# A change to a kernel

A Trainium2 kernel in raw Bass. Each change is traced through the code before it is run; then its result is given, and at the end why.

## The inputs

From the reference program:

~~~python
D_MODEL = 1024
BATCH = 1
SEQ = 512
DEPTH = 2
CHUNK = 64
N_MIXERS = 2
N_RWKV = (DEPTH + 1) // 2
N_MLSTM = DEPTH // 2
EPS = 1e-6
NEG = -1e30
RW_HEAD = 64
RW_HEADS = D_MODEL // RW_HEAD
LORA_W = 64
LORA_A = 64
LORA_G = 160
RW_SEGS = (D_MODEL, LORA_W, D_MODEL, D_MODEL, LORA_A, LORA_G)
RW_IN = sum(RW_SEGS)
GN_EPS = 64e-5
ML_HEADS = 8
ML_QK = D_MODEL // 2 // ML_HEADS
ML_V = D_MODEL // ML_HEADS
ML_QKW = 2 * ML_HEADS * ML_QK
ML_VW = ML_HEADS * ML_V
ML_IN = ML_QKW + 2 * ML_VW + 2 * ML_HEADS
CONV_W = 4
GATE_CAP = 15.0
D_FF = -(-(8 * D_MODEL) // (3 * 256)) * 256
N_RET_LAYERS = (DEPTH + 1) // 2
N_MLA_LAYERS = DEPTH // 2
ROPE_BASE = 10000.0
NORM_EPS = 1e-6
RET_HEADS = 4
RET_QK_DIM = D_MODEL // RET_HEADS
RET_V_DIM = 2 * RET_QK_DIM
RET_WIDTH = RET_HEADS * RET_V_DIM
RET_CHUNK = 128
MLA_HEADS = 16
MLA_NOPE = 128
MLA_ROPE = 64
MLA_V = 128
Q_LORA = 3 * D_MODEL // 4
KV_LORA = D_MODEL // 4
MLA_WIDTH = MLA_HEADS * MLA_V
Q_BLOCK = 128
PLE_DIM = 256
def setup_inputs(seed=0):
    out = dict(first_inputs(seed))
    for name, value in second_inputs(seed + 1).items():
        if name != "x":
            out[name + "_2"] = value
    return out
def setup_inputs(seed=0):
    import zlib
    import numpy as np
    out = dict(_drawn_inputs(seed))
    spreads = {}
    factors = {'rw_w2': 8.0,
     'rw_a0': 7.294,
     'rw_k_k': 6.302,
     'rw_k_a': 4.843,
     'rw_gn_w': 5.672,
     'rw_gn_b': 7.45,
     'ml_conv_b': 8.0,
     'ml_b_i': 23.401,
     'ml_hn_w': 4.421,
     'post_norm_g_2': 2.753,
     'ret_gn_g_2': 3.352,
     'mla_q_norm_g_2': 5.86,
     'mla_kv_norm_g_2': 3.603}
    for name, (base, spread) in spreads.items():
        noise = np.random.default_rng([zlib.crc32(name.encode()), seed]).standard_normal(out[name].shape)
        drawn = base * np.exp(spread * noise) if base else spread * noise
        out[name] = __import__('jax').numpy.asarray(drawn.astype(out[name].dtype))
    for name, factor in factors.items():
        out[name] = (out[name] * factor).astype(out[name].dtype)
    return out
~~~

## The kernel

This version passes the check below. Parts that the changes do not touch are left out, as marked.

~~~python
from contextlib import ExitStack
import numpy as np
import concourse.bass as bass
from concourse import mybir
F32 = mybir.dt.float32
F32R = mybir.dt.float32r
I32 = mybir.dt.int32
ALU = mybir.AluOpType
ACT = mybir.ActivationFunctionType
AX_X = mybir.AxisListType.X
P = 128
T = 512
D = 1024
KD = D // P
FF = 2816
# ... lines 16 to 20 left out
SBUF = 229344
# ... lines 22 to 41 left out
        self.sem, self.n = sem, 0
# ... lines 43 to 60 left out
class Chip:
    def __init__(self, nc, ctx, io):
# ... lines 63 to 77 left out
        self.ident = self.keep("ident", [P, P])
# ... lines 79 to 86 left out
        self.bank = [ctx.enter_context(nc.psum_tensor(f"bank{n}", [P, 512], F32)) for n in range(8)]
# ... lines 88 to 144 left out
    def keep_warm(self, pe, n, bank=7):
        for _ in range(n):
            pe.matmul(self.bank[bank][:, 0:P], self.ident[:, :], self.ones[:, :], start=True, stop=True)
# ... lines 148 to 157 left out
    def pe_features(self, pe, b0, u0, n, kt, rhs, before=None, split=None):
# ... lines 159 to 188 left out
        tiles = [(self.pair(u)[j][:, :], slice(j * P, (j + 1) * P)) for j in range(2)]
# ... lines 190 to 200 left out
    def pe_tokens(self, pe, b0, u0, n, kt, lhs, before=None, split=None, between=None):
# ... lines 202 to 236 left out
    def pe_long(self, pe, b0, u0, tiles, halves, kt, rhs, before=None, split=None):
        per = 2 * halves
# ... lines 239 to 273 left out
    def __init__(self, chip, b0, n, offset=None):
# ... lines 275 to 293 left out
    def wait(self, pe, b, i=0):
# ... lines 295 to 299 left out
    def __init__(self, chip, src, dst, tiles, gain, shift=None, bank=4, rstd=None, squares=None,
                 high=None, low=None, rooted=False, summed=False):
# ... lines 302 to 306 left out
        self.c, self.src, self.dst, self.tiles = chip, src, dst, tiles
        self.gain, self.shift, self.bank = gain, shift, chip.bank[bank]
# ... lines 309 to 364 left out
        sem = self.scaled[0] if self.shift or self.high else self.normed[0]
# ... lines 366 to 387 left out
class Step:
    def __init__(self, chip, name, results, tally=None):
        tally = tally or chip.step_tally()
        self.name, self.sem, self.base = name, tally.sem, tally.take(results)
    def of(self, k):
        return self.base + k + 1
# ... lines 394 to 396 left out
        self.sem = tally.sem
# ... lines 398 to 402 left out
        chip.entries[chip.phase] = self
class Tail:
# ... lines 405 to 414 left out
        chip.tail = self
# ... lines 416 to 436 left out
    def tensor(self, pe):
# ... lines 438 to 449 left out
        for j in range(T // P):
            mm = pe.matmul(c.bank[5][:, tok(j)], self.cols[:, j:j + 1].to_broadcast([P, P]), c.ident[:, :],
# ... lines 452 to 484 left out
        chip.entries[chip.phase] = self
# ... lines 486 to 491 left out
class RawTail:
# ... lines 493 to 499 left out
        chip.tail = self
    def next(self):
        return self.c.entries[self.phase + 1]
    def tile_scalar(self, act, n):
        nxt, S = self.next(), len(self.scales)
        self.ready(act, n)
        act.activation(nxt.high(n), self.c.x[:, n, :], ACT.Copy, scale=nxt.gain(n)).then_inc(nxt.rounded.sem, 1)
        for i, scale in enumerate(self.scales):
# ... lines 508 to 512 left out
        nxt, S = self.next(), len(self.scales)
# ... lines 514 to 524 left out
    def sums(self, pe, first):
        S = len(self.scales)
        for i in range(S):
            pe.wait_ge(self.added.sem, self.added.of(S * (KD - 3) + i))
            pe.matmul(self.c.bank[first + i][:, :], self.c.ones[:, :], self.acc[:, i, :], start=True, stop=False)
            pe.wait_ge(self.squared.sem, self.squared.of(S * (KD - 1) + i))
            pe.matmul(self.c.bank[first + i][:, :], self.c.ones[:, :], self.sq[:, i, (KD - 1) % 2, :],
# ... lines 532 to 547 left out
def ada_finish(chip, dve, first, last, biased, one_plus):
    dve.tensor_tensor(chip.mod[:, first:last], chip.mod[:, first:last], chip.v("ada_b")[:, first:last], ALU.add)\
       .then_inc(biased.sem, 1)
    dve.wait_ge(biased.sem, biased.of(0))
    for n in range(KD, 96, 24):
        if first <= n < last:
# ... lines 554 to 560 left out
class Rwkv:
    def __init__(self, chip):
# ... lines 563 to 571 left out
        chip.floor = chip.top
        self.grown, self.kept = PerPair(chip, "grown", 2, named=True), PerPair(chip, "kept", 1, named=True)
        self.keyed, self.s_mm = PerPair(chip, "keyed", 4, named=True), PerPair(chip, "s_mm", 4, named=True)
# ... lines 575 to 577 left out
        self.row_slots = [chip.over("ada_slot", [P, 2, D], F32, chip.ring_offset + 4 * SLOT * n) for n in (1, 3)]
# ... lines 579 to 581 left out
def sum_heads(chip, pe, out, n, products, cols=slice(0, T)):
# ... lines 583 to 585 left out
def spread_heads(chip, pe, out, n, rows):
    g, col = head_group(n), 32 * (n % 4) + 2 * (n // 4)
    for h in range(2):
        mm = pe.matmul(out[h * HEAD:(h + 1) * HEAD, :], chip.ident[g, col + h:col + h + 1].to_broadcast([32, HEAD]),
# ... lines 590 to 602 left out
def key(f, dve, p, keys, keys_free):
# ... lines 604 to 608 left out
    two = keys[:, :, :].rearrange("p (c a) n -> p c (a n)", a=2).rearrange("p c (a n) -> p c a n", n=CHUNK)
# ... lines 610 to 615 left out
def row_weights(chip, t):
    if t < 2 * KD:
        return chip.io["first"][6 + t // 2, :, t % 2 * D:(t % 2 + 1) * D]
# ... lines 619 to 632 left out
def rwkv_project(chip):
    chip.limit = SBUF
# ... lines 635 to 666 left out
    order = {s: n for n, s in enumerate("rkwavg")}
    rounds = {s: n for n, s in enumerate("rkv")}
# ... lines 669 to 681 left out
    part, mixed = Step(chip, "rw_part", 6 * KD), Step(chip, "rw_mixed", 6 * KD)
# ... lines 683 to 689 left out
    first, zeroed = Step(chip, "rw_first", 1), Step(chip, "rw_zeroed", 1)
# ... lines 691 to 697 left out
    def tensor(pe):
# ... lines 699 to 728 left out
        for j in range(T // P):
            mm = pe.matmul(chip.bank[4][:, tok(j)], rstd_cols[:, j:j + 1].to_broadcast([P, P]), chip.ident[:, :],
# ... lines 731 to 736 left out
        def first(k, n):
            return three(pe, chip.pair(u_r + n // 2)[n % 2][:, :], parts[n // 2], k, slice(n % 2 * P, (n % 2 + 1) * P),
                         moving("r")(k), k == 0, k == KD - 1)
        for k in range(KD - 2):
            ready("r")(k)
            for n in range(4):
# ... lines 743 to 745 left out
                first(k, n)
# ... lines 747 to 750 left out
        for n in range(4):
            for k in range(KD - 2, KD):
                if n == 0:
                    ready("r")(k)
                mm = first(k, n)
# ... lines 756 to 759 left out
        def head_sums(bank, products, step, half, done):
# ... lines 761 to 763 left out
            mm.then_inc(done.sem, 1)
# ... lines 765 to 775 left out
        for k in range(KD):
            for j, s in enumerate("wa"):
# ... lines 778 to 932 left out
    def vector(dve):
# ... lines 934 to 1023 left out
        dve.memset(f.e[:, :, 0:1], 1.0).then_inc(first.sem, 1)
# ... lines 1025 to 1043 left out
        dve.wait_ge(first.sem, first.of(0))
        dve.wait_ge(chain.sem, chain.of(3 * KD - 1))
        dve.wait_ge(bonus.sem, bonus.of(KD - 1))
        for n in range(2):
            key(f, dve, n, f.first_keys[n], lambda: chip.wait_tile(dve, b_v + 1 + n, 1))
# ... lines 1049 to 1054 left out
    def sync(sp, phase):
        x = chip.io["x"].rearrange("(k p) t -> p k t", p=P)
        sp.dma_start(chip.c_row[:, :], chip.io["c"].to_broadcast([P, D])).then_inc(c_in.sem, 16)
# ... lines 1058 to 1060 left out
        for n in range(2):
            sp.dma_start(w_first[:, n, :], chip.io["first"][n]).then_inc(w_in[n].sem, 16)
        for i in range(4):
            chip.load(sp, b_sh + i)
            sp.dma_start(scales[i // 2][:, i % 2, :], chip.io["first"][2 + i]).then_inc(scale_in[i].sem, 16)
# ... lines 1066 to 1079 left out
    def __init__(self, chip, name, per, pairs=KD, named=False):
        self.per = per
        self.step = Step(chip, "ch_" + name, per * pairs, chip.tally("ch_" + name) if named else None)
        self.sem = self.step.sem
    def wait(self, eng, p, k=None):
        eng.wait_ge(self.sem, self.step.of(p * self.per + (self.per - 1 if k is None else k)))
def rwkv_chunks(chip):
# ... lines 1087 to 1091 left out
    chip.top = chip.x_offset
# ... lines 1093 to 1095 left out
    chip.top = low_top
# ... lines 1097 to 1108 left out
    chip.top = f.e_offset + 4 * NC_ * (2 * CHUNK + 1)
# ... lines 1110 to 1117 left out
    def per(name, n, pairs=KD):
        return PerPair(chip, name, n, pairs)
    chip.entries[chip.phase] = f
    cleared, bsum_copied = Step(chip, "ch_cleared", 1), Step(chip, "ch_bsum_copied", 1)
    grown, kept, keyed, s_mm = f.grown, f.kept, f.keyed, f.s_mm
# ... lines 1123 to 1147 left out
    ada_sum, f.last_merged = f.row_sums, y1_out
# ... lines 1149 to 1184 left out
    def tensor(pe):
        def scores(p, part):
            for n in range(4):
                c = 4 * part + n
                for h in range(2):
                    mm = pe.matmul(chip.bank[first_bank(p) + 2 * part + h][:, n * P:(n + 1) * P]
                                   .rearrange("p (a t) -> p a t", a=2), keys_of(p)[rows(h), c, :], f.all[rows(h), 0:5:4, p, chunk(c)], start=True, stop=True)
                    if n == 3:
                        mm.then_inc(s_mm.sem, 1)
# ... lines 1194 to 1201 left out
        def keys(p):
            for c in range(NC_):
                mm = pe.transpose(chip.bank[first_bank(p) + 2 + c // 4][:, (c % 4) * P:(c % 4 + 1) * P], keys_of(p)[:, c, :],
                                  chip.ident[:, :])
                if c % 4 == 3:
                    mm.then_inc(bk_mm.sem, 1)
        def turned_rows(p):
            for n in range(4):
                mm = pe.transpose(chip.bank[first_bank(p)][:, n * P:(n + 1) * P], f.nkk[:, p, n * P:(n + 1) * P],
                                  chip.ident[:, :])
# ... lines 1212 to 1324 left out
        for part in SCORES_AT[0]:
# ... lines 1326 to 1601 left out
    def vector(dve):
        def next_key(p):
            key(f, dve, p, keys_of(p), lambda: bk_mm.wait(dve, p - 1) if p > 2 else None)
# ... lines 1605 to 1613 left out
        def solve_blocks(p):
# ... lines 1615 to 1624 left out
            for j in range(1, 8):
# ... lines 1626 to 1628 left out
                dve.tensor_tensor(product8[:, :, 0:j, 0:j], y_blocks[:, :, 0:j, 0:j],
                                  low_blocks[:, :, 0:j, j].unsqueeze(2).to_broadcast([64, 2, j, j]), ALU.mult)\
# ... lines 1631 to 1634 left out
        def start_corner(p):
            y_all = square(sub[:, p % 2, 1, :])
            solved.wait(dve, p, 13)
            dve.tensor_tensor(product, low_all[:, 0:8, 8:16].unsqueeze(2).to_broadcast([64, 8, 8, 8]),
                              y_all[:, 8:16, 8:16].rearrange("p k j -> p j k").unsqueeze(1)
                              .to_broadcast([64, 8, 8, 8]), ALU.mult).then_inc(solved.sem, 1)
            solved.wait(dve, p, 14)
            dve.tensor_reduce(half[:, :, :], product, AX_X, ALU.add).then_inc(solved.sem, 1)
        def finish_corner(p):
            y_all = square(sub[:, p % 2, 1, :])
            solved.wait(dve, p, 15)
            dve.tensor_tensor(product, y_all[:, 0:8, 0:8].unsqueeze(2).to_broadcast([64, 8, 8, 8]),
                              half[:, :, :].rearrange("p k j -> p j k").unsqueeze(1).to_broadcast([64, 8, 8, 8]),
# ... lines 1648 to 1656 left out
        def mask(n):
# ... lines 1658 to 1662 left out
            for m, part in enumerate(SCORES_AT.get(n, (0, 1))):
                for h in range(2):
                    s_mm.wait(dve, n, 2 * m + h)
                    dve.tensor_tensor(SC[n % 3][:, h, 4 * part:4 * part + 4, CHUNK:3 * CHUNK],
                                      bank(first_bank(n) + 2 * part + h, P),
                                      chip.k("causal").unsqueeze(1).to_broadcast([P, 4, P]), ALU.mult)\
# ... lines 1669 to 1740 left out
        def decay_of(g, c):
            return ends[:, half_pairs * g:half_pairs * (g + 1), c:c + 1].to_broadcast([P, half_pairs, CHUNK])
        def part(buf, g):
            return buf[:, half_pairs * g:half_pairs * (g + 1), :]
# ... lines 1745 to 1789 left out
        ada_sum.wait(dve, 2 * KD - 1)
        ada_finish(chip, dve, 3 * KD, 5 * KD, ada_biased, ada_one_plus)
        collect_late(NC_ - 1)
    def gpsimd(pool):
        zeros_out.wait(pool, 0)
        for p in range(KD):
# ... lines 1796 to 1804 left out
            for par in range(2):
                pool.tensor_tensor(Lm[p % 2][rows(par), :, :], scores_of(p, par)[:, :, 2 * CHUNK:3 * CHUNK],
                                   chip.k("levels")[rows(par), 0:CHUNK].unsqueeze(1)
                                   .to_broadcast([64, NS, CHUNK]), ALU.mult).then_inc(level.sem, 1)
# ... lines 1809 to 1830 left out
    def sync(sp, phase):
# ... lines 1832 to 1883 left out
        for p in range(3, KD):
# ... lines 1885 to 1895 left out
            if p == KD - 3:
                ada_sum.wait(sp, ROWS_IN_FIRST_SLOT - 1)
# ... lines 1898 to 1907 left out
def rwkv_output(chip):
    chip.limit = SBUF - 8 * SLOT
    f = chip.rwkv
    rows = chip.keep("gn_rows", [P, T])
# ... lines 1912 to 1972 left out
    def scalar(act):
# ... lines 1974 to 1977 left out
        for n, cols in enumerate(halves):
# ... lines 1979 to 1996 left out
    def vector(dve):
        def gate(n):
            dve.tensor_tensor(z[:, n, :], f.r[:, n, :], f.cum[:, n, :], ALU.mult).then_inc(with_gate.sem, 1)
        for n, cols in enumerate(halves):
            dve.wait_ge(root.sem, root.of(n))
            dve.reciprocal(rows[:, cols], rows[:, cols]).then_inc(inverse.sem, 1)
            if n == 0:
                gate(0)
# ... lines 2005 to 2008 left out
        for n in range(KD):
# ... lines 2010 to 2015 left out
            if n + 1 < KD:
                gate(n + 1)
# ... lines 2018 to 2022 left out
        def gains(half, first, last):
            for n in range(first, last):
# ... lines 2025 to 2039 left out
    chip.floor = chip.base_floor
    return tensor, scalar, vector, gpsimd, sync
def residual(chip, dve, b0, u0, gain, tail, second_half=None):
# ... lines 2043 to 2054 left out
class Seven:
    A11, S1, S2, A12, S3, S4, A22 = range(7)
    QUARTER = KD // 2
    def __init__(self, chip, blocks, behind, lower, s1, s2, s4, extra, moving, banks):
# ... lines 2059 to 2061 left out
        self.done, self.seeded = Step(chip, "seven_done", 5 * n), Step(chip, "seven_seeded", 3 * n)
# ... lines 2063 to 2082 left out
    def wait_done(self, eng, d, i):
# ... lines 2084 to 2087 left out
        else:
            n = {self.A11: 0, self.S1: 1, self.S2: 2, self.S3: 3, self.S4: 4}[i]
            eng.wait_ge(self.done.sem, self.done.of(5 * d + n))
# ... lines 2091 to 2157 left out
    def product(self, pe, d, i, name, fresh):
        pe.wait_ge(self.rest.sem, self.rest.of(7 * d + i))
        w_high, w_low, bank = self.high_place(d, i), self.place(d, i, 1), self.bank(d, name)
# ... lines 2161 to 2171 left out
        mm.then_inc(self.done.sem, 1)
# ... lines 2173 to 2253 left out
def ffn(chip, layer):
# ... lines 2255 to 2266 left out
    for part in FF_UNITS:
# ... lines 2268 to 2276 left out
    ada_slot = chip.keep("ada_slot", [P, 2, D])
    extra = chip.keep("extra_high", [P, 3, KD // 2, 2 * P], F32R)
    first = Split(chip, b0, 2)
    Entry(chip, first, b0, norm)
# ... lines 2281 to 2287 left out
    for p, d in enumerate(firsts):
# ... lines 2289 to 2300 left out
    rows = [(chip.io["gains"][layer, 1, n // 4][:, n % 4, :], m + 40 + n) for n in range(KD)]
# ... lines 2302 to 2306 left out
    ada_sum = Step(chip, "ada_sum", len(rows))
# ... lines 2308 to 2312 left out
    more = (4, 1, 2) if ada_next else (0, 0, 0)
# ... lines 2314 to 2320 left out
    def hidden_place(t, d, half):
        p = [p for p, part in enumerate(FF_UNITS) if d in part][0]
# ... lines 2323 to 2326 left out
    def tensor(pe):
        def parts(k):
            return h_high[:, k, :], h_low[:, k, :]
        chip.pe_first(pe, b0, u0, KD, parts, lambda k: norm.wait_high(pe, k), lambda k: norm.wait(pe, k), first)
        chip.pe_features(pe, b0 + 1, u0 + 1, 1, KD, parts, split=first)
        seven.set_bits(pe, h_high[:, 0, :])
        for p, part in enumerate(FF_UNITS):
# ... lines 2334 to 2354 left out
    def scalar(act):
# ... lines 2356 to 2361 left out
        def gate(d, half):
# ... lines 2363 to 2385 left out
        for p, part in enumerate(FF_UNITS):
            b, u = downs[p]
            for d in part:
# ... lines 2389 to 2411 left out
                gate(d, 0)
# ... lines 2413 to 2418 left out
                gate(d, 1)
# ... lines 2420 to 2445 left out
    def vector(dve):
        rows_done = [0]
        def take_rows(count):
            for t in range(rows_done[0], rows_done[0] + count):
                dve.wait_ge(here[t % 2].sem, here_base[t % 2] + 16 * (t // 2 + 1))
                ada_tile(chip, dve, ada_slot[:, t % 2, :], rows[t][1]).then_inc(ada_sum.sem, 1)
# ... lines 2452 to 2510 left out
        for p, part in enumerate(FF_UNITS):
# ... lines 2512 to 2549 left out
            if p == 0:
                dve.wait_ge(ada_sum.sem, ada_sum.of(KD - 1))
                ada_finish(chip, dve, m + 40, m + 48, gain_biased, gain_none)
                dve.wait_ge(gain_biased.sem, gain_biased.of(0))
            if p + 1 == len(FF_UNITS):
                if ada_next:
                    dve.wait_ge(ada_sum.sem, ada_sum.of(len(rows) - 1))
# ... lines 2557 to 2588 left out
    def sync(sp, phase):
        sent = [0]
        def send_rows(count):
            for t in range(sent[0], sent[0] + count):
                if t >= 2:
                    sp.wait_ge(ada_sum.sem, ada_sum.of(t - 2))
                sp.dma_start(ada_slot[:, t % 2, :], rows[t][0]).then_inc(here[t % 2].sem, 16)
# ... lines 2596 to 2614 left out
    return tensor, scalar, vector, gpsimd, sync
def mlstm(chip):
    m = 48
    H = ML_HEADS
    ST = T // P
    W = ML_V + 1
    h, h_high, h_low = chip.keep_pair("h", [P, KD, T])
    qk_offset = chip.top
    qk = chip.keep("qk", [P, KD, T])
    v_offset = chip.top
    v = chip.keep("v_tok", [P, ST, H, W])
    og_offset = chip.top
    og = chip.keep("o_gate", [P, KD, T])
    z_low = chip.over("z_low", [P, KD, T], F32R, og_offset)
    m_offset = chip.top
    m_all = chip.keep("m_all", [P, H, T])
    z_high = chip.over("z_high", [P, KD, T], F32R, m_offset)
    wts = chip.over("weights", [P, 2, 10 * P], F32, chip.top)
    pad = chip.keep("conv_in", [P, 2, T + CONV_W - 1])
    conv = chip.keep("conv_out", [P, 2, T])
    ones_row = chip.keep("ones_row", [40, T])
    dg = chip.keep("m_diagonal", [P, 2, T])
    nd = chip.keep("num_den", [P, ST, W])
    squares = chip.keep("num_squares", [P, ST, P])
# ... lines 2639 to 2645 stand in the diff
    ada_slot = chip.keep("ada_slot", [P, 2, D])
    rows = range(ADA_EARLY, 40)
    here = [chip.tally(f"ada_here{s}") for s in range(2)]
    here_base = [t.take(16 * len(rows) // 2) for t in here]
    ada_sum = Step(chip, "ada_sum", len(rows))
    biased, one_plus = Step(chip, "ada_biased", 1), Step(chip, "ada_one_plus", 1)
    norm = Norm(chip, lambda k: chip.x[:, k, :], lambda k: h[:, k, :], KD,
                lambda k: chip.mod[:, m + 8 + k:m + 9 + k], lambda k: chip.mod[:, m + k:m + k + 1],
                high=lambda k: h_high[:, k, :], low=lambda k: h_low[:, k, :], rstd=chip.tail.rstd, rooted=True)
    b_qk, u_qk = chip.take_blocks(4), chip.take_groups(4)
    b_g, u_g = chip.take_blocks(1), chip.take_groups(1)
    b_v, u_v = chip.take_blocks(4), chip.take_groups(4)
    b_o, u_o = chip.take_blocks(4), chip.take_groups(4)
    b_w, u_w = chip.take_blocks(4), chip.take_groups(4)
    split = Split(chip, b_qk, 17)
# ... lines 2661 to 2671 stand in the diff
    scaled, t_mm = Step(chip, "ml_scaled", ST * H), Step(chip, "ml_t_mm", H)
    half, og_ready = Step(chip, "ml_half", 2), Step(chip, "ml_og", H)
    z_mul, z_rounded, z_ready = Step(chip, "ml_z_product", H), Step(chip, "ml_z_rounded", H), Step(chip, "ml_z", H)
    OFF = {0: 4 * P, 2: 7 * P, 1: 8 * P}
    ROWS_BEHIND = {3: (0, 1), 4: (2,), 5: (3,), 6: (4,), 7: (5, 6), 8: (7, 8), 10: range(9, 15), 11: range(15, 18)}
    def part(hd):
        return slice(64 * (hd % 2), 64 * (hd % 2) + 64)
    def weight(hd, i, j):
        at_ = i * P if i == j else OFF[i] + (j - i - 1) * P
        return wts[:, hd % 2, at_:at_ + P]
    def turned_bank(hd):
        if hd == H - 1:
            return chip.bank[4]
        return chip.pair(u_o + (hd + 1) // 2 + 1)[(hd + 1) % 2]
    def last_bank(hd):
        return chip.pair(u_o + hd // 2 + 1)[1 - hd % 2]
    def tensor(pe):
        def parts(k):
            return h_high[:, k, :], h_low[:, k, :]
# ... lines 2691 to 2697 stand in the diff
            mm.then_inc(cols_mm.sem, 1)
            for n in range(ST):
                mm = pe.matmul(chip.bank[6][:, n * H:(n + 1) * H], mt[:, n * P:(n + 1) * P], chip.ident[0:H, 0:H],
                               start=True, stop=True)
            mm.then_inc(cols_mm.sem, 1)
# ... lines 2703 to 2726 stand in the diff
                pe.wait_ge(nd_copy.sem, nd_copy.of(2 * (hd - 1)))
            chip.wait_pair(pe, u_o + hd // 2 + 1)
            if hd >= 2:
                pe.wait_ge(z_mul.sem, z_mul.of(hd - 2))
            for j in range(ST):
                out = last_bank(hd)[:, 0:W] if j == ST - 1 else chip.bank[7][:, j * W:(j + 1) * W]
                for i in range(j + 1):
                    mm = pe.matmul(out, weight(hd, i, j), v[:, i, hd, :], start=(i == 0), stop=(i == j))
                if j >= ST - 2:
                    mm.then_inc(nd_mm.sem, 1)
        def turn(hd):
            pe.wait_ge(scaled.sem, scaled.of(ST * hd + ST - 1))
            if hd < H - 1:
                chip.wait_pair(pe, u_o + (hd + 1) // 2 + 1)
            for j in range(ST):
                mm = pe.transpose(turned_bank(hd)[:, j * P:(j + 1) * P], nd[:, j, 0:P], chip.ident[:, :])
            mm.then_inc(t_mm.sem, 1)
        def out_gate(hd):
            b, u = b_o + hd // 2, u_o + hd // 2
            if hd % 2 == 0:
                split.wait(pe, b)
                chip.wait_pair(pe, u)
                if hd:
# ... lines 2750 to 2756 left out
        def out_tile(n, first, last):
            b = b_w + n // 2
            for k in range(first, last):
# ... lines 2760 to 2781 left out
        pe.wait_ge(bc_ready.sem, bc_ready.of(H - 1))
        pe.wait_ge(enm_ready.sem, enm_ready.of(0))
        pe.wait_ge(cols_ready.sem, cols_ready.of(0))
        pe.wait_ge(qk_ready.sem, qk_ready.of(KD - 1))
        pe.wait_ge(padded.sem, padded.of(2))
        scores(0)
        for hd in range(H):
# ... lines 2789 to 2812 left out
    def scalar(act):
        def silu(n):
            act.wait_ge(taps.sem, taps.of(4 * n + 3))
            act.activation(qk[:, n, :], conv[:, n % 2, :], ACT.Silu, bias=chip.v("conv_b")[:, n:n + 1])\
               .then_inc(qk_ready.sem, 1)
# ... lines 2818 to 2831 left out
        act.activation(gb[:, :], chip.v("gate_b")[0:40, :], ACT.Copy, scale=1.0 / GATE_CAP).then_inc(gate.sem, 1)
        act.wait_ge(gate.sem, gate.of(0))
        chip.wait_tile(act, b_g, 1)
        act.activation(lf, chip.pair(u_g)[0][32:32 + H, :], ACT.Tanh, bias=gb[32:32 + H, 1:2],
                       scale=1.0 / GATE_CAP).then_inc(gate.sem, 1)
        act.activation(li, chip.pair(u_g)[0][0:H, :], ACT.Tanh, bias=gb[0:H, 0:1],
                       scale=1.0 / GATE_CAP).then_inc(gate.sem, 1)
        act.wait_ge(gate.sem, gate.of(2))
        act.sem_inc(chip.pair_free[u_g % 2], 2)
        split.high(act, b_g + 2)
        act.activation(lf, lf, ACT.Exp, scale=-GATE_CAP).then_inc(gate.sem, 1)
        act.wait_ge(gate.sem, gate.of(3))
        act.activation(lf, lf, ACT.Ln, bias=chip.ones[32:32 + H, 0:1]).then_inc(gate.sem, 1)
        for s in range(4):
            for j in range(2):
                chip.wait_tile(act, b_v + s, j)
                act.activation(v[:, 2 * j:2 * j + 2, 2 * s:2 * s + 2, 0:ML_V],
                               chip.pair(u_v + s)[j][:, :].rearrange("p (a b n) -> p a b n", a=2, b=2), ACT.Copy)\
                   .then_inc(chip.pair_free[(u_v + s) % 2], 1)
            split.high(act, b_v + s + 2)
            if s == 2:
                act.wait_ge(cols_mm.sem, cols_mm.of(1))
                act.activation(enm[:, :, :], chip.bank[6][:, 0:ST * H].rearrange("p (a n) -> p a n", a=ST), ACT.Exp,
                               scale=-1.0).then_inc(enm_ready.sem, 1)
        def exponentials(hd):
            act.wait_ge(dgm.sem, dgm.of(hd))
            act.wait_ge(bc_ready.sem, bc_ready.of(hd))
            if hd == 0:
                act.wait_ge(cols_ready.sem, cols_ready.of(0))
                act.wait_ge(qk_ready.sem, qk_ready.of(KD - 1))
            if hd >= 2:
                act.wait_ge(nd_mm.sem, nd_mm.of(2 * (hd - 2) + 1))
            for i in range(ST):
                act.activation(weight(hd, i, i), dg[:, hd % 2, i * P:(i + 1) * P], ACT.Exp,
                               bias=ecol[:, i, hd:hd + 1], scale=-1.0).then_inc(ex.sem, 1)
# ... lines 2867 to 2872 stand in the diff
            act.wait_ge(nd_mm.sem, nd_mm.of(2 * hd + 1))
            act.activation(nd[:, 0:ST - 1, :], chip.bank[7][:, 0:(ST - 1) * W].rearrange("p (a n) -> p a n", a=ST - 1),
                           ACT.Copy).then_inc(nd_copy.sem, 1)
            act.activation(nd[:, ST - 1, :], last_bank(hd)[:, 0:W], ACT.Copy).then_inc(nd_copy.sem, 1)
        def scale(hd):
            act.wait_ge(factor.sem, factor.of(hd))
            for j in range(ST):
                act.activation(nd[:, j, 0:P], nd[:, j, 0:P], ACT.Copy, scale=cols[:, 5, j, :]).then_inc(scaled.sem, 1)
# ... lines 2881 to 2886 stand in the diff
                copy_sums(hd - 1)
            if hd >= 2:
                round_z(hd - 2)
            if hd + 1 < H:
# ... lines 2891 to 2896 stand in the diff
               .then_inc(chip.pair_free[u % 2], 1)
            if hd % 2:
                split.high(act, b_o + hd // 2 + 2)
        copy_sums(H - 1)
        round_z(H - 2)
        scale(H - 1)
        round_z(H - 1)
        split.high(act, b_w + 2)
        tail.square(act, 0)
        tail.square(act, 1)
        split.high(act, b_w + 3)
        tail.square(act, 2)
        tail.square(act, 3)
        tail.next().split.high(act, tail.next().b0)
        for n in range(4, KD - 1):
            tail.square(act, n)
        tail.scalar(act)
    def vector(dve):
        rows_done = [0]
        def take_rows(count):
            for t in range(rows_done[0], rows_done[0] + count):
                dve.wait_ge(here[t % 2].sem, here_base[t % 2] + 16 * (t // 2 + 1))
                ada_tile(chip, dve, ada_slot[:, t % 2, :], 48 + rows[t]).then_inc(ada_sum.sem, 1)
            rows_done[0] += count
# ... lines 2921 to 2923 left out
        for n in range(KD):
            u = u_qk + n // 2
            dve.wait_ge(chip.pair_free[u % 2], 2 * (u // 2) + n % 2 + 1)
            if n >= 2:
                dve.wait_ge(qk_ready.sem, qk_ready.of(n - 2))
            for j in range(CONV_W):
                w = chip.v("conv_w")[:, j * KD + n:j * KD + n + 1]
                src, dst = pad[:, n % 2, j:j + T], conv[:, n % 2, :]
                if j == 0:
                    dve.tensor_scalar(dst, src, w, None, ALU.mult).then_inc(taps.sem, 1)
                else:
                    dve.wait_ge(taps.sem, taps.of(4 * n + j - 1))
                    dve.scalar_tensor_tensor(out=dst, in0=src, scalar=w, in1=dst, op0=ALU.mult, op1=ALU.add)\
                       .then_inc(taps.sem, 1)
            if n % 2:
                take_rows(1)
        take_rows(3)
        dve.wait_ge(gate.sem, gate.of(4))
        dve.wait_ge(padded.sem, padded.of(1))
        dve.tensor_tensor_scan(lfc, ones_row[32:32 + H, :], lf, 0.0, ALU.mult, ALU.subtract).then_inc(gate_v.sem, 1)
        dve.wait_ge(gate_v.sem, gate_v.of(0))
        dve.tensor_copy(bsum, lfc).then_inc(gate_v.sem, 1)
        dve.wait_ge(gate_v.sem, gate_v.of(1))
        dve.scalar_tensor_tensor(out=ee, in0=li, scalar=GATE_CAP, in1=bsum, op0=ALU.mult, op1=ALU.subtract)\
           .then_inc(gate_v.sem, 1)
# ... lines 2949 to 2960 stand in the diff
        take_rows(3)
        def weigh(hd):
# ... lines 2963 to 2969 stand in the diff
        def normalise(hd):
            d = nd[:, :, ML_V:W]
            dve.wait_ge(nd_copy.sem, nd_copy.of(2 * hd + 1))
            if hd:
                dve.wait_ge(scaled.sem, scaled.of(ST * hd - 1))
            dve.scalar_tensor_tensor(out=dn, in0=d, scalar=-1.0, in1=enm[:, :, hd:hd + 1], op0=ALU.mult, op1=ALU.max)\
               .then_inc(den.sem, 1)
            for j in range(ST):
                dve.scalar_tensor_tensor(out=squares[:, j, :], in0=nd[:, j, 0:P], scalar=1.0 / ML_V,
                                         in1=nd[:, j, 0:P], op0=ALU.mult, op1=ALU.mult,
                                         accum_out=ms[:, j, :]).then_inc(sq.sem, 1)
                if j == 0:
                    dve.wait_ge(den.sem, den.of(5 * hd))
                    dve.tensor_tensor(dn, dn, d, ALU.max).then_inc(den.sem, 1)
                if j == 1:
                    dve.wait_ge(den.sem, den.of(5 * hd + 1))
                    dve.reciprocal(rd, dn).then_inc(den.sem, 1)
            dve.wait_ge(den.sem, den.of(5 * hd + 2))
            dve.wait_ge(sq.sem, sq.of(ST * hd + ST - 1))
            dve.tensor_tensor(q, ms, rd, ALU.mult).then_inc(den.sem, 1)
            dve.wait_ge(den.sem, den.of(5 * hd + 3))
            dve.tensor_tensor(q, q, rd, ALU.mult).then_inc(den.sem, 1)
            dve.wait_ge(power.sem, power.of(2 * hd + 1))
            dve.tensor_tensor(fac, root, rd, ALU.mult).then_inc(factor.sem, 1)
# ... lines 2994 to 2998 left out
        for hd in range(H):
# ... lines 3000 to 3007 left out
        dve.wait_ge(ada_sum.sem, ada_sum.of(len(rows) - 1))
# ... lines 3009 to 3011 left out
    def gpsimd(pool):
        def mask(hd):
            pool.wait_ge(bc_ready.sem, bc_ready.of(hd))
# ... lines 3015 to 3049 left out
        for hd in range(H):
# ... lines 3051 to 3068 left out
    def sync(sp, phase):
        for n in range(17):
# ... lines 3071 to 3073 left out
            for t in ROWS_BEHIND.get(n, ()):
                if t >= 2:
                    sp.wait_ge(ada_sum.sem, ada_sum.of(t - 2))
                sp.dma_start(ada_slot[:, t % 2, :], chip.io["ada_next"][rows[t]]).then_inc(here[t % 2].sem, 16)
# ... lines 3078 to 3082 left out
class Rope:
    def __init__(self, chip, column, tables_first=False):
        self.chip, self.column = chip, column
# ... lines 3086 to 3095 left out
    def load(self, act):
        act.dma_start(self.pos[:, :], self.chip.io["pos"].to_broadcast([P, T])).then_inc(self.pos_ready.sem, 16)
# ... lines 3098 to 3107 left out
    def reduce(self, dve):
# ... lines 3109 to 3118 left out
        for q, part in enumerate((TWO_PI_1, TWO_PI_2, TWO_PI_3)):
# ... lines 3120 to 3132 left out
        chip.post, self.chip, self.phase = self, chip, chip.phase
    def next(self):
        return self.chip.entries[self.phase + 1]
def retention(chip):
    ST, RH = T // P, RET_HEADS
# ... lines 3138 to 3162 left out
    before = chip.tail
# ... lines 3164 to 3169 left out
    both, roots, inverse = Step(chip, "ret_both", 1), Step(chip, "ret_in_root", 2), Step(chip, "ret_inverse", 2)
# ... lines 3171 to 3178 left out
    s_mm, wt = Step(chip, "ret_scores", RH * ST), Step(chip, "ret_weight", RH * ST)
# ... lines 3180 to 3191 left out
    def tensor(pe):
# ... lines 3193 to 3205 left out
        def scores(hd):
# ... lines 3207 to 3209 left out
            for i in range(ST):
# ... lines 3211 to 3215 left out
                mm.then_inc(s_mm.sem, 1)
# ... lines 3217 to 3231 left out
        def spread_rstd(hd):
            pe.wait_ge(recip.sem, recip.of(hd))
            for t in range(ST):
                mm = pe.matmul(chip.bank[1][:, tok(t)], rstd_col[:, t:t + 1].to_broadcast([P, P]), chip.ident[:, :],
# ... lines 3236 to 3241 left out
        for i in range(ST):
            mm = pe.matmul(chip.bank[6][:, i:i + 1], rho[:, tok(i)], chip.ident[:, 0:1],
# ... lines 3244 to 3247 left out
        for hd, (b, u) in enumerate(heads):
# ... lines 3249 to 3259 left out
        def out_tile(r, tile, first, last):
# ... lines 3261 to 3263 left out
            for n in range(first, last):
# ... lines 3265 to 3287 left out
    def scalar(act):
# ... lines 3289 to 3318 left out
        def round_weights(hd):
            for i in range(ST):
                act.wait_ge(wt.sem, wt.of(hd * ST + i))
# ... lines 3322 to 3335 left out
        def round_z(first, last):
            for n in range(first, last):
                act.wait_ge(z_ready.sem, z_ready.of(n))
                act.activation(z_high[:, n, :], z[:, n, :], ACT.Copy).then_inc(z_rounded.sem, 1)
        for hd, (b, u) in enumerate(heads):
# ... lines 3341 to 3367 left out
    def vector(dve):
# ... lines 3369 to 3401 left out
        def rope_of(hd, m):
# ... lines 3403 to 3410 left out
            for r, (a, f) in enumerate(((x1, rope.cos), (x2, rope.sin), (x2, rope.cos), (x1, rope.sin))):
# ... lines 3412 to 3414 left out
            for a, op in enumerate((ALU.subtract, ALU.add)):
# ... lines 3416 to 3435 left out
        def weights(hd):
            for i in range(ST):
                n = hd * ST + i
                dve.wait_ge(s_mm.sem, s_mm.of(n))
                if hd and i == 0:
                    dve.wait_ge(o_mm.sem, o_mm.of(hd * VT - 1))
                dve.scalar_tensor_tensor(out=weight[:, later(i)], in0=chip.bank[4 + i][:, i * P:T],
                                         scalar=float(RET_QK) ** -0.5, in1=fall[:, hd, 0:T - i * P],
                                         op0=ALU.mult, op1=ALU.mult).then_inc(wt.sem, 1)
# ... lines 3445 to 3457 left out
        def finish(hd, each=None):
# ... lines 3459 to 3468 left out
        def rest_of_z(first, last):
            for n in range(first, last):
# ... lines 3471 to 3474 left out
        for hd in range(RH):
# ... lines 3476 to 3512 left out
        chip.entries[chip.phase] = self
        split.prefetched = split.swapped = True
    def tensor(self, pe):
        chip = self.c
# ... lines 3517 to 3536 left out
        chip, a = self.c, self.a
# ... lines 3538 to 3607 left out
def ple(chip, layer):
# ... lines 3609 to 3612 left out
    chip.top = chip.base_floor + 4 * 6 * KD * T
# ... lines 3614 to 3618 left out
    gate = Step(chip, "ple_gate", KD)
# ... lines 3620 to 3623 left out
        tail, chip.out_ready = None, added
# ... lines 3625 to 3629 left out
    def scalar(act):
        for n in range(KD):
# ... lines 3632 to 3635 left out
            act.activation(sig[:, n % 2, :], chip.pair(u)[n % 2][:, :], ACT.Sigmoid).then_inc(gate.sem, 1)
            act.wait_ge(gate.sem, gate.of(n))
# ... lines 3638 to 3651 left out
    def vector(dve):
        for n in range(KD):
            dve.wait_ge(gate.sem, gate.of(n))
# ... lines 3655 to 3661 left out
def mla(chip):
    ST, H = T // P, MLA_HEADS
# ... lines 3664 to 3689 left out
    chip.top = chip.base_floor + 7 * 4 * KD * T
# ... lines 3691 to 3697 left out
    kn_high, kn_low = (chip.over("k_nope_" + n, [P, 4, T], F32R, k_offset + 16 * T * i)
                       for i, n in enumerate(("high", "low")))
    assert k_offset + 32 * T <= chip.limit
    before = chip.tail
# ... lines 3702 to 3724 left out
    s_mm = Step(chip, "mla_scores", H * ST)
# ... lines 3726 to 3739 left out
    def turned_place(hd, i):
        bank, first = {0: (0, 0), 1: (1, P), 2: (2 + (hd + 1) % 2, 0), 3: (1, 0)}[i]
        return chip.bank[bank][:, first:first + WIDE[i]]
    def row(j, first=0, last=None):
        at_ = P * (j * (j + 1) // 2)
        return slice(at_ + first * P, at_ + (j + 1 if last is None else last) * P)
    def tensor(pe):
# ... lines 3747 to 3756 left out
        chip.pe_features(pe, b_g, u_g, 4, KD, h_parts, split=split)
# ... lines 3758 to 3762 left out
        for qt in range(4):
# ... lines 3764 to 3788 left out
            def scores(hd):
                a = hd % 4
                for j in range(ST):
# ... lines 3792 to 3798 left out
                    pe.matmul(out, qr[:, a, tok(j)], kr_low[:, keys], start=False, stop=True).then_inc(s_mm.sem, 1)
            def values(hd):
                for i in TURNS:
# ... lines 3802 to 3804 left out
                    for j in range(i, ST):
                        if i == 0:
                            pe.wait_ge(soft.sem, soft.of(hd * ST + j))
                        mm = pe.transpose(out[:, tok(j - i)], pr[:, row(j, i, i + 1)], chip.ident[:, :])
# ... lines 3809 to 3844 left out
    def scalar(act):
# ... lines 3846 to 3859 left out
        def gate(n):
# ... lines 3861 to 3864 left out
        for n in range(8):
            gate(n)
        q_norm.root_and_round(act, each=lambda k: gate(8 + k))
        kv_norm.root_and_round(act)
        gate(14)
        gate(15)
# ... lines 3871 to 3934 left out
    def vector(dve):
# ... lines 3936 to 3938 left out
        for n in range(QT + CT):
# ... lines 3940 to 3948 left out
            if n == 4:
                for j, f in enumerate((rope.cos, rope.sin)):
# ... lines 3951 to 3954 left out
        def turn_pair(n, out, x1, x2, cos=rope.cos[:, :], sin=rope.sin[:, :]):
            for m, (a, b) in enumerate(((x1, cos), (x2, sin), (x2, cos), (x1, sin))):
# ... lines 3957 to 3969 left out
        def gate(n):
# ... lines 3971 to 3975 left out
        def rest_of_z(first, last):
            for n in range(first, last):
# ... lines 3978 to 3980 left out
        for n in range(8):
            gate(n)
# ... lines 3983 to 3986 left out
        q_norm.vector(dve, each=lambda k: gate(8 + k))
        kv_norm.vector(dve)
        gate(14)
        gate(15)
        for qt in range(4):
# ... lines 3992 to 4003 left out
            for half, op in enumerate((ALU.subtract, ALU.add)):
# ... lines 4005 to 4036 left out
            def maxima(hd):
                for j in range(ST):
# ... lines 4039 to 4042 left out
                    dve.wait_ge(s_mm.sem, s_mm.of(n))
# ... lines 4044 to 4088 left out
def block_trunk(nc, io, phases):
    with ExitStack() as ctx:
        chip = Chip(nc, ctx, io)
# ... lines 4092 to 4094 left out
        for phase in phases:
            chip.begin_phase()
            first = chip.blocks
            program = phase(chip)
            programs.append(program[:4])
            syncs.append((range(first, chip.blocks), program[4] if len(program) > 4 else None))
# ... lines 4101 to 4109 left out
        def _(sp):
            for n, (blocks, sync) in enumerate(syncs):
# ... lines 4112 to 4122 left out
        def _(pe):
            for n, (tensor, _, _, _) in enumerate(programs):
# ... lines 4125 to 4129 left out
        def _(act):
            for n, (_, scalar, _, _) in enumerate(programs):
# ... lines 4132 to 4135 left out
        def _(dve):
# ... lines 4137 to 4142 left out
            for n, (_, _, vector, _) in enumerate(programs):
# ... lines 4144 to 4147 left out
        def _(pool):
            pool.memset(chip.ident[:, :], 0.0).then_inc(const_ready, 1)
            pool.wait_ge(const_ready, CONSTS - 1)
            pool.affine_select(out=chip.ident[:, :], in_=chip.ident[:, :], compare_op=ALU.not_equal, fill=1.0,
                               base=0, pattern=[[-1, P]], channel_multiplier=1).then_inc(const_ready, 1)
            for n, (_, _, _, gpsimd) in enumerate(programs):
# ... lines 4154 to 4188 left out
def stream_ffn(i, layer):
    w, w_down = i["ffn_w_gu"][layer], i["ffn_w_down"][layer]
    both = weight_blocks(w[:, :2 * P], KD, P), weight_blocks(w[:, FF:FF + 2 * P], KD, P)
    out = [np.stack([np.stack([side[t, :, :KD * P].reshape(P, KD, P) for side in both], 2).reshape(P, SLOT)
                     for t in range(2)])]
    gate, up = (weight_blocks(w[:, n * FF:(n + 1) * FF], KD, 2 * P) for n in range(2))
    row = 0
    for part, n in zip(FF_UNITS, FF_PARTS):
        for d in part:
            out += [gate[d + 1:d + 2], up[d + 1:d + 2]]
# ... lines 4199 to 4238 left out
def vectors(i):
    conv = tiles(i["ml_conv_w"][0])
    gate = np.zeros((P, 2), np.float32)
    gate[:ML_HEADS, 0], gate[32:32 + ML_HEADS, 1] = i["ml_b_i"][0], i["ml_b_f"][0]
    parts = {
# ... lines 4244 to 4246 left out
        "hn_w": tiles(i["ml_hn_w"]), "gate_b": gate, "final_w": tiles(i["final_w"]), "c": tiles(i["c"]),
# ... lines 4248 to 4256 left out
    s, t, same = p % 64, q % 64, p // 64 == q // 64
# ... lines 4258 to 4277 left out
def ada_blocks(i, first, last):
    return [ada_tiles(i, 0).reshape(24, 2, P, D).transpose(0, 2, 1, 3).reshape(24, P, 2 * D)[first:last]]
# ... lines 4280 to 4290 left out
def kernel(**inputs):
# ... lines 4292 to 4294 left out
    arrays = {
# ... lines 4296 to 4298 left out
        "first": first_blocks(i),
# ... lines 4300 to 4314 left out
~~~

## The check

Each version is built for the chip and then run in the instruction-level simulator with its race detector on. The run must end, and the outputs must be finite and agree with the reference within bounds. A version can fail by a data race, a semaphore race, a deadlock, NaN or inf, wrong values, a read of memory that it has not written, or a refusal by the build. The simulator fills memory that was never written with NaN and refuses most reads of bytes that still belong to an earlier tile.

## Change 1, to the kernel above

~~~diff
--- before.py
+++ after.py
@@ -2639,7 +2639,7 @@
     cols = chip.keep("token_cols", [P, 7, ST, 1])
     rows = chip.keep("gate_rows", [40, 5, T])
     li, bsum, ee, mm_, mt = (rows[0:H, n, :] for n in range(5))
-    lf, lfc = rows[32:32 + H, 0, :], rows[32:32 + H, 1, :]
+    lf, lfc, mm_far = (rows[32:32 + H, n, :] for n in (0, 1, 3))
     gb = chip.keep("gate_bias", [40, 2])
     ecol, enm = chip.keep("e_col", [P, ST, H]), chip.keep("exp_neg_m", [P, ST, H])
     hn = chip.keep("half_hn", [P, KD])
@@ -2661,11 +2661,13 @@
     Entry(chip, split, b_qk, norm)
     tail = Tail(chip, v_offset, u_w)
     padded, taps, qk_ready = Step(chip, "ml_padded", 3), Step(chip, "ml_taps", 4 * KD), Step(chip, "ml_qk", KD)
-    gate, gate_v = Step(chip, "ml_gate", 5), Step(chip, "ml_gate_v", 5)
+    gate, gate_v = Step(chip, "ml_gate", 5), Step(chip, "ml_gate_v", 6)
     cols_mm, cols_ready, enm_ready = Step(chip, "ml_cols_mm", 2), Step(chip, "ml_cols", 1), Step(chip, "ml_enm", 1)
-    bc_mm, bc_ready = Step(chip, "ml_bc_mm", H), Step(chip, "ml_bc", H)
+    bc_mm, bc_ready = [Step(chip, f"ml_bc_mm{n}", H // 2) for n in range(2)], Step(chip, "ml_bc", H)
     dgm, ex = Step(chip, "ml_masked", H), Step(chip, "ml_exp", 7 * H)
-    s_mm, wt = Step(chip, "ml_s_mm", 3 * H), Step(chip, "ml_weight", 3 * H)
+    s_mm = [Step(chip, f"ml_s_mm{n}", k * H) for n, k in enumerate((1, 2, 1))]
+    wt, doubled = Step(chip, "ml_weight", 3 * H), Step(chip, "ml_doubled", 2 * H)
+    copies = ada_slot[:, 0, :]
     nd_mm, nd_copy = Step(chip, "ml_nd_mm", 2 * H), Step(chip, "ml_nd_copy", 2 * H)
     sq, den, power, factor = Step(chip, "ml_sq", ST * H), Step(chip, "ml_den", 5 * H), Step(chip, "ml_pow", 2 * H), \
         Step(chip, "ml_factor", H)
@@ -2691,7 +2693,7 @@
         def z_parts(k):
             return z_high[:, k, :], z_low[:, k, :]
         def gate_columns():
-            pe.wait_ge(gate_v.sem, gate_v.of(4))
+            pe.wait_ge(gate_v.sem, gate_v.of(5))
             for n in range(ST):
                 mm = pe.matmul(chip.bank[7][:, n * H:(n + 1) * H], ee[:, n * P:(n + 1) * P], chip.ident[0:H, 0:H],
                                start=True, stop=True)
@@ -2703,24 +2705,26 @@
         def broadcast(hd):
             if hd >= 2:
                 pe.wait_ge(bc_ready.sem, bc_ready.of(hd - 2))
-            pe.matmul(chip.bank[4 + hd % 2][:, :], chip.ident[0:H, hd:hd + 1].to_broadcast([H, P]), mm_,
-                      start=True, stop=True).then_inc(bc_mm.sem, 1)
+            first = 32 * (hd % 2)
+            g = slice(first, first + H)
+            pe.matmul(chip.bank[4 + hd % 2][:, :], chip.ident[g, first + hd:first + hd + 1].to_broadcast([H, P]),
+                      mm_far if hd % 2 else mm_, start=True, stop=True).then_inc(bc_mm[hd % 2].sem, 1)
         def scores(hd):
-            key, query = qk[part(hd), 4 + hd // 2, :], qk[part(hd), hd // 2, :]
-            def score(out, i, t0):
+            home, away = part(hd), part(hd + 1)
+            near = qk[home, 4 + hd // 2, :], qk[home, hd // 2, :]
+            far = copies[away, T:2 * T], copies[away, 0:T]
+            def score(out, i, t0, side):
+                key, query = side
                 return pe.matmul(out, key[:, i * P:(i + 1) * P], query[:, t0:t0 + out.shape[1]], start=True, stop=True)
             if hd:
-                pe.wait_ge(wt.sem, wt.of(3 * (hd - 1)))
+                pe.wait_ge(wt.sem, wt.of(3 * (hd - 1) + 2))
+            pe.wait_ge(doubled.sem, doubled.of(2 * hd + 1))
+            score(chip.bank[5][:, 0:3 * P], 0, P, near).then_inc(s_mm[1].sem, 1)
             for i in range(ST):
-                mm = score(chip.bank[4][:, i * P:(i + 1) * P], i, i * P)
-            mm.then_inc(s_mm.sem, 1)
-            if hd:
-                pe.wait_ge(wt.sem, wt.of(3 * (hd - 1) + 1))
-            score(chip.bank[5][:, 0:3 * P], 0, P)
-            score(chip.bank[5][:, 3 * P:T], 2, 3 * P).then_inc(s_mm.sem, 1)
-            if hd:
-                pe.wait_ge(wt.sem, wt.of(3 * (hd - 1) + 2))
-            score(chip.bank[6][:, 0:2 * P], 1, 2 * P).then_inc(s_mm.sem, 1)
+                mm = score(chip.bank[4][:, i * P:(i + 1) * P], i, i * P, far)
+            mm.then_inc(s_mm[0].sem, 1)
+            score(chip.bank[6][:, 0:2 * P], 1, 2 * P, near).then_inc(s_mm[2].sem, 1)
+            score(chip.bank[5][:, 3 * P:T], 2, 3 * P, far).then_inc(s_mm[1].sem, 1)
         def sums(hd):
             pe.wait_ge(wt.sem, wt.of(3 * hd + 2))
             if hd:
@@ -2867,6 +2871,16 @@
             for i in (0, 2, 1):
                 act.activation(wts[:, hd % 2, OFF[i]:OFF[i] + (ST - 1 - i) * P], m_all[:, hd, (i + 1) * P:T], ACT.Exp,
                                bias=ecol[:, i, hd:hd + 1], scale=-1.0).then_inc(ex.sem, 1)
+        def double(hd):
+            if hd == 0:
+                act.wait_ge(qk_ready.sem, qk_ready.of(KD - 1))
+                act.wait_ge(ada_sum.sem, ada_sum.of(len(rows) - 2))
+            if hd >= 2:
+                act.wait_ge(s_mm[0].sem, s_mm[0].of(hd - 2))
+                act.wait_ge(s_mm[1].sem, s_mm[1].of(2 * (hd - 2) + 1))
+            for n in range(2):
+                act.activation(copies[part(hd + 1), n * T:(n + 1) * T], qk[part(hd), 4 * n + hd // 2, :], ACT.Copy)\
+                   .then_inc(doubled.sem, 1)
         def copy_sums(hd):
             if hd:
                 act.wait_ge(t_mm.sem, t_mm.of(hd - 1))
@@ -2881,6 +2895,8 @@
         def round_z(hd):
             act.wait_ge(z_mul.sem, z_mul.of(hd))
             act.activation(z_high[:, hd, :], og[:, hd, :], ACT.Copy).then_inc(z_rounded.sem, 1)
+        double(0)
+        double(1)
         exponentials(0)
         for hd in range(H):
             if hd:
@@ -2891,6 +2907,8 @@
                 exponentials(hd + 1)
             if hd:
                 scale(hd - 1)
+            if hd + 2 < H:
+                double(hd + 2)
             chip.wait_tile(act, b_o + hd // 2, hd % 2)
             u = u_o + hd // 2
             act.activation(og[:, hd, :], chip.pair(u)[hd % 2][:, :], ACT.Tanh, scale=0.5)\
@@ -2949,12 +2967,13 @@
         dve.wait_ge(gate_v.sem, gate_v.of(2))
         dve.tensor_tensor_scan(mm_, ee, ee, 0.0, ALU.max, ALU.max).then_inc(gate_v.sem, 1)
         dve.wait_ge(gate_v.sem, gate_v.of(3))
+        dve.tensor_copy(mm_far, mm_).then_inc(gate_v.sem, 1)
         dve.tensor_tensor(mt, bsum, mm_, ALU.add).then_inc(gate_v.sem, 1)
         dve.wait_ge(cols_mm.sem, cols_mm.of(0))
         dve.tensor_copy(ecol[:, :, :], chip.bank[7][:, 0:ST * H].rearrange("p (a n) -> p a n", a=ST))\
            .then_inc(cols_ready.sem, 1)
         for hd in range(H):
-            dve.wait_ge(bc_mm.sem, bc_mm.of(hd))
+            dve.wait_ge(bc_mm[hd % 2].sem, bc_mm[hd % 2].of(hd // 2))
             dve.tensor_copy(m_all[:, hd, :], chip.bank[4 + hd % 2][:, :]).then_inc(bc_ready.sem, 1)
             if hd % 2:
                 take_rows(2)
@@ -2963,7 +2982,7 @@
             w = wts[:, hd % 2, :]
             for n, (a, b, bank, done) in enumerate(((0, 4 * P, 4, 3), (4 * P, 8 * P, 5, 5), (8 * P, 10 * P, 6, 6))):
                 dve.wait_ge(ex.sem, ex.of(7 * hd + done))
-                dve.wait_ge(s_mm.sem, s_mm.of(3 * hd + n))
+                dve.wait_ge(s_mm[n].sem, s_mm[n].of(2 * hd + 1 if n == 1 else hd))
                 dve.scalar_tensor_tensor(out=w[:, a:b], in0=chip.bank[bank][:, 0:b - a], scalar=float(ML_QK) ** -0.5,
                                          in1=w[:, a:b], op0=ALU.mult, op1=ALU.mult).then_inc(wt.sem, 1)
         ms, dn, rd, q, root, fac = (cols[:, n, :, :] for n in range(6))
~~~

### Trace

1. The diff, hunk by hunk.
- `mm_far` is `rows[32:40, 3, :]`, a new name on partitions 32 to 39.
- `gate_v` grows to 6; `bc_mm` becomes two Steps of 4; `s_mm` three Steps of 8, 16 and 8; `doubled` is new with 16; `copies` is `ada_slot[:, 0, :]`.
- `gate_columns` waits for `gate_v.of(5)`.
- `broadcast` takes odd heads from partitions 32 to 39 (`ident`, `mm_far`), banks 4 and 5.
- `scores` is reordered, with `near` operands from `qk` and `far` operands from `copies`, banks 4, 5, 6, one `wt` wait and a `doubled` wait.
- `double` is new on ScalarE: two copies from `qk` into `copies`.
- `double(0)`, `double(1)` precede `exponentials(0)`; `double(hd + 2)` enters the loop.
- VectorE gains `tensor_copy(mm_far, mm_)`; its `bc_mm` and `s_mm` waits are re-indexed.

2. Is `mm_far` written before TensorE reads it, and are its bytes free? `lf` and `lfc` use columns 0 and 1 of partitions 32 to 39, so column 3 has no other user. The copy follows `dve.wait_ge(gate_v.sem, gate_v.of(3))`, the scan that writes `mm_`. It is increment 5, and `mt` is increment 6. All six come from VectorE, so `gate_v.of(5)` is met only with every one done. The call sites of `gate_columns` and `broadcast` are left out; the old `broadcast` read `mm_` with no wait of its own, and the only printed TensorE wait on `gate_v` is the one in `gate_columns`. The copy has one SBUF input starting at partition 0 and an output starting at 32, the mirror of `tensor_copy(bsum, lfc)`. The following `tensor_tensor(mt, bsum, mm_)` has both inputs in quadrant 0.

3. Does `broadcast` select the right row? For hd = 1, `ident[32:40, 33:34]` is 1 at partition 33, local row 1. For hd = 7, column 39 selects local row 7. Both operands start at partition 32. Even heads use row tile 0 and bank 4, odd heads row tile 32 and bank 5, so the tiles never share a bank here. VectorE waits `bc_mm[0].of(0)`, `bc_mm[1].of(0)`, up to `bc_mm[1].of(3)` for hd = 7. Each semaphore has four increments, each from one tile.

4. Do the contents of `copies` match their use? `double(hd)` writes n = 0, `qk[part(hd), hd // 2]`, the query, to columns 0 to 511, and n = 1, `qk[part(hd), 4 + hd // 2]`, the key, to columns 512 to 1023. `far` is `(copies[away, T:2 * T], copies[away, 0:T])`, unpacked as key, query. `away` is `part(hd + 1)`, the same partitions `double` writes: 64 to 127 for hd = 0, 0 to 63 for hd = 7. The width 2T = 1024 equals D. `doubled.of(2 * hd + 1)` is 2, 8 and 16 increments for hd = 0, 3 and 7, and the calls run in order 0, 1, 2 to 7. ScalarE reads 64 partitions from one start and writes 64 at another; both starts are 0 or 64, and the Trainium skill does not say that this is refused.

5. Is slot 0 of `ada_slot` free when `double(0)` writes it? `ROWS_BEHIND` sends t = 0 to 17, so `len(rows)` is 18. VectorE takes 4 + 3 + 8 + 3 = 18 rows before `weigh`, the same number. The last even row is t = 16, and `ada_sum.of(len(rows) - 2)` is exactly its reader's increment. That reader waited on `here[0]` for the last DMA into slot 0, so no DMA follows. Row 17 uses slot 1 only.

6. Can the new ScalarE wait close a cycle? Row 16 needs the `m_all` copies (TensorE broadcasts, which need `gate_v`) and the SP DMA of row 16, sent behind block n = 11. Blocks count 0 to 3 for `b_qk`, 4 for `b_g`, 5 to 8 for `b_v`, 9 to 12 for `b_o`, so block 11 is `b_o + 2`. ScalarE's last earlier `split.high` is `b_v + 3 + 2`, block 10, and block 11 is rounded only in the head loop. The DMA rows wait on `ada_sum.of(t - 2)` alone; the slot wait of the block 11 load is left out. In the passing code rows 15 to 17 already precede `weigh(0)`, and the rounding of block 11 comes at hd = 1 after `copy_sums(0)`, which needs `weigh(0)`. What moves earlier than row 16 is only the position before `exponentials(0)` and the first `Tanh`; the load of block 11 would have to depend on `out_gate(0)` finishing for this to hang, and no printed line shows that.

7. Is `copies` overwritten while TensorE reads it? `double(hd)` shares its half with head hd − 2. The far readers of that head are the four bank 4 matmuls and the last bank 5 matmul. For hd = 2 the waits are `s_mm[0].of(0)` and `s_mm[1].of(1)`; for hd = 7, `s_mm[0].of(5)` and `s_mm[1].of(11)`. Value 2 of `s_mm[1]` needs both bank 5 matmuls of head 0, since head 1's wait behind `wt.of(2)`. `double(hd + 2)` needs only `scores(hd)`, which needs `wt` of head hd − 1 and `double(hd)`, both earlier.

8. Do the `weigh` waits hold? n = 0 waits `s_mm[0].of(hd)`, n = 1 `s_mm[1].of(2 * hd + 1)`, n = 2 `s_mm[2].of(hd)`. The three removed `wt` waits are covered by `wt.of(3 * (hd - 1) + 2)`, the count of all three VectorE reads of banks 4, 5, 6. The second `start=True` in bank 5 clears bits only, and nothing accumulates there.

9. Are the two bank 5 writes of `scores` ordered? For hd = 0, `score(chip.bank[5][:, 0:3 * P], 0, P, near)` takes operands from partitions 0 to 63, and `score(chip.bank[5][:, 3 * P:T], 2, 3 * P, far)` from partitions 64 to 127. The Trainium skill, "TensorE: Matmul & The Clock Gate", has the row of the tile position follow the operands' start partition, so these are different row tiles, both writing all 128 partitions of bank 5. Before the change both came from `part(hd)`. The Trainium skill, "PSUM — Partial Sum Buffer", states that different row tiles cannot access one bank at the same time, that software must synchronise them, and that disjoint columns do not help. Between the two stand four far matmuls into bank 4 and one near matmul into bank 6, and no `pe.wait_ge`. The first increments `s_mm[1]`, but `scores` never waits on it. The TensorE page does give matmuls program order in start and end, yet it also shows different row groups running concurrently; ending in order does not make the later one start after the earlier ends. The intervening matmuls give distance in time, not an ordering edge. The pair is unsynchronised for all eight heads, with the halves swapped for odd ones.

10. Weighing. Steps 2 to 5, 7 and 8 close on their waits and indices. The cycle in step 6 is not shown by printed lines. Step 9 is a same-bank write pair from two row tiles with no wait, present first in `scores(0)`. The doubt is whether the five matmuls between them are counted as separation. The forecast is a PSUM bank conflict reported as a data race.

Verdict before the run: it fails with a data race (chance of passing: 42 in 100).

### Result

The version failed with a data race.

~~~text
PsumBankConflict: PSUM bank conflict (core 0): PE WRITE(bank5) and the earlier PE WRITE(bank5) both use PSUM bank 5, partitions 0-31, and nothing orders them: the earlier instruction is PE instruction #5745 and engine PE is only synchronized with PE instructions through #5744. PSUM collision: two Tensor Engine matmuls from different row tiles (stationary operands at SBUF partitions 0 and 64, tiling mode 64x128) write the same PSUM bank quadrant (partitions 0-127 and 0-127) without ordering. The PE array runs different row tiles of one tiling mode concurrently; on trn2 this is NRT error 1004 (PSUM_COLLISION) at 4 or more fp32 columns per matmul and silently wrong sums at 1-2 columns.
Prior Instruction I-7395 :  PE Matmult wait:S[step27]>=12 out=[dt.float32@bank5_set:[[512, 128], [1, 384]]] in=[dt.float32@qk_97_145_set+128:[[4096, 64], [1, 384]], dt.float32@qk_97_145_set+2048:[[4096, 64], [1, 128]]] start_tensor_calc=True stop_tensor_calc=True tile_size=(64, 128) tile_position=(0, 0)  update:S[step24]++1
Current Instruction I-7401 :  PE Matmult out=[dt.float32@bank5_set+384:[[512, 128], [1, 128]]] in=[dt.float32@ada_slot_116_164_set+131456:[[2048, 64], [1, 128]], dt.float32@ada_slot_116_164_set+131840:[[2048, 64], [1, 128]]] start_tensor_calc=True stop_tensor_calc=True tile_size=(64, 128) tile_position=(64, 0)  update:S[step24]++1
~~~

## Trying a fix

Step 9 found this: I-7395 is the near matmul of `scores(0)` into bank 5, tile position (0, 0), and I-7401 the far one at column 384, tile position (64, 0). A repair must make TensorE wait for the near increment of `s_mm[1]` before the far write.

~~~diff
--- before.py
+++ after.py
@@ -2725,4 +2725,5 @@
             mm.then_inc(s_mm[0].sem, 1)
             score(chip.bank[6][:, 0:2 * P], 1, 2 * P, near).then_inc(s_mm[2].sem, 1)
+            pe.wait_ge(s_mm[1].sem, s_mm[1].of(2 * hd))
             score(chip.bank[5][:, 3 * P:T], 2, 3 * P, far).then_inc(s_mm[1].sem, 1)
         def sums(hd):
~~~

`s_mm[1].of(2 * hd)` counts both matmuls of every earlier head plus the near one of this head, all issued before the wait, so it orders the pair without a cycle and changes no count. Banks 4 and 6 change row tile only across heads, behind the `wt` wait. The run reached `scores(0)`, so the wait doubted in step 6 did not hang. A left-out reuse of the `ada_slot` bytes after this phase is the main remaining risk. Chance of passing: 87 in 100.

The patched version passed the check.

The pass confirms that the added wait orders the two bank 5 writes of every head and that the kernel ends; the patched version was not run on a chip. It cures the fault and gives up only the possible overlap of the last far matmul with the near matmul into bank 5. "A repair must make TensorE wait" is too strong: `near` in place of `far` in that bank 5 line would leave one row tile there.

## Why change 1 failed

The rule comes from the message and from the Trainium skill, "PSUM — Partial Sum Buffer": different row tiles of one tiling mode may not write one bank and 32-partition quadrant at once, and software must synchronise them. Before the change both writes took operands from `part(hd)`, one row tile. A chip reports error 1004 if the two writes overlap; whether five intervening matmuls leave them overlapping is not run.

The trace in hindsight. The forecast was right, and step 9 decided it. The result settles step 10's doubt: the five intervening matmuls are not counted as ordering. The patched version ran to its end with the `ada_sum` wait of step 6 and the cross-partition copies of step 4 unchanged, so that wait closes no cycle and those copies are accepted. Step 2 rested on left-out call sites of `gate_columns` and `broadcast`. Step 6 rested on left-out load lines and assumed the block numbering behind `ROWS_BEHIND`. Its sentence on what moves "earlier than row 16" is wrong: the new ScalarE wait puts `exponentials(0)`, `exponentials(1)` and the first `Tanh` behind VectorE's use of row 16.

To carry over. When a change moves some matmuls' operands to another start partition, list the writers of each PSUM bank and 32-partition quadrant with their row tile and tiling mode, and check that two different row tiles of one tiling mode on one bank and quadrant have between them a TensorE wait that is met only after the earlier one completes, or an explicit TensorE drain. Disjoint columns and intervening matmuls are not an ordering.
